# A change to a kernel

A Trainium2 kernel in raw Bass. Each change is traced through the code before it is run; then its result is given, and at the end why.

## The inputs

From the reference program:

~~~python
D_MODEL = 1024
BATCH = 1
SEQ = 256
DEPTH = 1
HEAD_DIM = 64
MIX_WIDTH = D_MODEL
FOX_WIDTH = MIX_WIDTH // 2
SB_WIDTH = MIX_WIDTH - FOX_WIDTH
N_FOX_HEADS = FOX_WIDTH // HEAD_DIM
N_SB_HEADS = SB_WIDTH // HEAD_DIM
IN_PROJ_WIDTH = 3 * FOX_WIDTH + 3 * SB_WIDTH + N_FOX_HEADS
Q_BLOCK = 128
N_MEM = 256
N_XATTN_HEADS = 4
XATTN_HEAD_DIM = D_MODEL // N_XATTN_HEADS
N_GROUPS = 4
EXPERTS_PER_GROUP = 4
N_EXPERTS = N_GROUPS * EXPERTS_PER_GROUP
TOP_K_IN_GROUP = 2
D_FF_EXPERT = D_MODEL // 4
EPS = 1e-6
DEPTH_2 = 2
GRID_W = 64
CTX_LEN = 256
GROUP_W = D_MODEL // N_GROUPS
A_HEADS = GROUP_W // HEAD_DIM
A_KV_HEADS = A_HEADS // 2
A_WINDOW = 128
BLK = 128
CONV_CH = GROUP_W
CONV_K = 31
C_HEADS = GROUP_W // HEAD_DIM
C_QK_DIM = HEAD_DIM // 2
C_V_DIM = HEAD_DIM
D_HEADS = GROUP_W // HEAD_DIM
NA_KH = 8
NA_KW = 16
FFN_HIDDEN = -(-8 * D_MODEL // (3 * 256)) * 256
IN_WIDTH = sum(PROJ_SIZES)
SPLIT_IDX = tuple(int(v) for v in np.cumsum(PROJ_SIZES)[:-1])
def setup_inputs(seed=0):
    out = dict(first_inputs(seed))
    for name, value in second_inputs(seed + 1).items():
        if name != "x":
            out[name + "_2"] = value
    return out
def setup_inputs(seed=0):
    import zlib
    import numpy as np
    out = dict(_drawn_inputs(seed))
    spreads = {}
    factors = {'norm_fox_out': 2.826,
     'norm_sb_out': 2.811,
     'norm_xattn': 8.0,
     'norm_mem': 8.0,
     'norm_ffn': 3.066,
     'b_router_group': 195.369,
     'b_router_expert': 6.523,
     'attn_sink_2': 34.484,
     'conv_b_2': 8.0,
     'conv_ln_g_2': 10.114,
     'conv_ln_b_2': 50.886,
     'diff_lq1_2': 8.0,
     'diff_lk1_2': 8.0,
     'diff_lq2_2': 7.302,
     'diff_lk2_2': 8.0,
     'diff_subln_g_2': 11.863,
     'na_rpb_2': 44.591,
     'norm_final': 7.928,
     'norm2_g_2': 3.949}
    for name, (base, spread) in spreads.items():
        noise = np.random.default_rng([zlib.crc32(name.encode()), seed]).standard_normal(out[name].shape)
        drawn = base * np.exp(spread * noise) if base else spread * noise
        out[name] = __import__('jax').numpy.asarray(drawn.astype(out[name].dtype))
    for name, factor in factors.items():
        out[name] = (out[name] * factor).astype(out[name].dtype)
    return out
~~~

## The kernel

This version passes the check below. Parts that the changes do not touch are left out, as marked.

~~~python
from contextlib import ExitStack
import numpy as np
import concourse.bass as bass
from concourse import mybir
F32 = mybir.dt.float32
F32R = mybir.dt.float32r
BF16 = mybir.dt.bfloat16
ACT = mybir.ActivationFunctionType
ALU = mybir.AluOpType
AX = mybir.AxisListType
P = 128
D = 1024
KC = D // P
S = 256
ST = S // P
# ... lines 16 to 18 left out
HD = 64
X_HEADS = 4
GROUPS, PER_GROUP = 4, 4
EXPERTS = GROUPS * PER_GROUP
D_EXP = 256
# ... lines 24 to 30 stand in the diff
LAST_PASS = [FIRST_PASS[e] + len(RANK_TILES[rank]) - 1 for e, rank in enumerate(EXPERT_RANKS)]
LAST_OF_TILE = [max(p for p, (_, t) in enumerate(PASSES) if t == tile) for tile in range(SLOT_TILES)]
FIRST_OF_TILE = [min(p for p, (_, t) in enumerate(PASSES) if t == tile) for tile in range(SLOT_TILES)]
LAYERS = 2
GRID_W = 64
# ... lines 36 to 42 left out
W_IN2 = 2560
W2_ORDER = [2, 3, 0, 1, 4, 5, 6, 7, 8, 9]
CONV_FROM = 3
VALUES_AT = 8
NEG = -1e30
# ... lines 48 to 53 stand in the diff
HIGH_SLOTS = 3
ACT_EXP_LN = 6
ACT_SILU = 18
ACT_SIGMOID = 2
VEC_ROWS = [("norm_mix", 8), ("norm_xattn", 8), ("norm_mem", 8), ("norm_ffn", 8), ("norm_final", 8),
# ... lines 59 to 93 left out
        at = np.arange(P) % half
# ... lines 95 to 105 left out
    at, off = {}, 0
    for name, a in parts.items():
        at[name] = (off, a.shape[1])
# ... lines 109 to 118 left out
    def mark(self, key, by=1):
        self.n += by
        self.counts[key] = self.n
        return self.sem, by
    def at(self, key):
        return self.sem, self.counts.get(key, 1)
def weight_tiles(a):
    def cut(w, r0, rows, c0, cols):
        return w[r0:r0 + rows, c0:c0 + cols].rearrange("(k p) c -> p k c", p=P)
    tiles = []
    def add(name, w, r0, rows, c0, cols=TILE_C):
        tiles.append((name, cut(w, r0, rows, c0, cols), rows // P, cols))
    def planned(phase, step=0):
        return ADA_PLAN.get((phase, step), [])
    def ada(items):
# ... lines 134 to 138 left out
        for step in range(11):
# ... lines 140 to 146 left out
    for step in range(11):
# ... lines 148 to 150 left out
    for step in range(8):
# ... lines 152 to 157 left out
            tiles.append((("down", PASSES[p - 1][0]), None, D_EXP // P, D))
# ... lines 159 to 163 left out
        for step in range(60):
# ... lines 165 to 183 left out
ADA_PLAN = {}
# ... lines 185 to 189 left out
        for step in steps:
# ... lines 191 to 196 left out
_plan_ada("gap", 7, range(8))
# ... lines 198 to 205 left out
def mixer_program(nc, a, out, counts):
    tiles = weight_tiles(a)
    tile_at = {t[0]: i for i, t in enumerate(tiles)}
    split_names = [t[0] for t in tiles if t[0][0] != "ada"]
    split_at = {n: i for i, n in enumerate(split_names)}
# ... lines 211 to 217 stand in the diff
        held[slot] = name
    first_expert, last_expert = tile_at["gate", 0], tile_at["down", EXPERTS - 1]
    def leaves(r):
        name = tiles[r][0]
        if name[0] in ("gate", "up"):
# ... lines 223 to 230 stand in the diff
    for r, (name, *_) in enumerate(tiles):
        if r == first_expert:
            free_from.update({RAW_SLOTS + i: -0.5 for i in range(MORE_SLOTS)})
        slot = min((i for i in free_from if i < RAW_SLOTS or name[0] in ("gate", "up")), key=lambda i: (free_from[i], i))
        raw_slot.append(slot)
        raw_before.append(held.get(slot))
        free_from[slot], held[slot] = leaves(r), name
    with ExitStack() as ctx:
# ... lines 239 to 262 left out
        work = sb("work", [P, 4096])
# ... lines 264 to 314 left out
        gates = work[:, G0:G0 + 2 * EXPERTS].rearrange("p (t e) -> p t e", t=ST)
# ... lines 316 to 326 left out
        raw_loaded = [signal(f"raw_loaded{i}") for i in range(RAW_SLOTS + MORE_SLOTS)]
# ... lines 328 to 332 left out
        dve_step = signal("dve_step")
        pool_step = signal("pool_step")
# ... lines 335 to 341 left out
        order_ready = signal("order_ready")
# ... lines 343 to 387 left out
        pool_done = signal("pool_done")
# ... lines 389 to 393 left out
        dve_misc = signal("dve_misc")
# ... lines 395 to 441 left out
        def group(name, banks=1):
# ... lines 443 to 472 left out
        for l in range(LAYERS):
            for stream in MIX_STREAMS[l]:
# ... lines 475 to 479 left out
                for h in range(0, 4, 2):
                    for t in range(ST):
                        waiting = []
                        for x in (h, h + 1):
# ... lines 484 to 489 left out
                            mix_units[l].append(dict(subs=subs, parts=parts, now=waiting if x > h else [],
                                                     group=("C", l, stream), last=x == 3 and t == 1))
# ... lines 492 to 587 left out
        class Step:
            def __init__(self, eng, sig):
                self.eng, self.sig = eng, sig
            def ready(self, ins):
                sem, by = self.sig.mark(self.sig.n + 1)
                ins.then_inc(sem, by)
                self.eng.wait_ge(sem, self.sig.n)
# ... lines 595 to 601 left out
        def more_slot(slot):
            i = slot - RAW_SLOTS
            loads = proj[:, i * KC * 2 * S:(i + 1) * KC * 2 * S].rearrange("p (k c) -> p k c", k=KC)
            return loads[:, :, 0:S], (hid_hi, hid_lo)[i][:, :, 0:S]
        def raw_chunks(r):
            slot = raw_slot[r]
            return raw[:, slot, :].rearrange("p (k c) -> p k c", k=KC) if slot < RAW_SLOTS else more_slot(slot)[0]
        def lo_chunks(r):
            slot = raw_slot[r]
            return w_lo[:, slot, :].rearrange("p (k c) -> p k c", k=KC) if slot < RAW_SLOTS else more_slot(slot)[1]
        def load_first_pair(sp):
            for half in range(2):
                for kind in ("gate", "up"):
                    r = tile_at[kind, 0]
                    ks = slice(half * KC // 2, (half + 1) * KC // 2)
                    sem = raw_loaded[raw_slot[r]].mark((kind, 0), 16) if half else first_loaded.mark(kind, 16)
                    sp.dma_start(raw_chunks(r)[:, ks, :], expert_weights(sp, (kind, 0))[:, ks, :]).then_inc(*sem)
        def load_tiles(sp, first, last):
# ... lines 620 to 625 stand in the diff
                    sp.wait_ge(*gathered.at((KC - 1, 1)))
                if name == ("gate", 0):
                    sp.wait_ge(*tile_used.at(raw_before[tile_at["up", 0]]))
                    sp.wait_ge(*order_ready.at("order"))
                    load_first_pair(sp)
                elif name == ("up", 0):
                    pass
                elif name[0] in ("gate", "up"):
                    sp.dma_start(raw_chunks(r), expert_weights(sp, name)).then_inc(*loaded.mark(name, 16))
                else:
                    dst = raw[:, slot, 0:k * cols].rearrange("p (k c) -> p k c", k=k)
                    if name[0] == "down":
                        sp.dma_start(dst, expert_weights(sp, name)).then_inc(*loaded.mark(name, 16))
                    elif name[0] == "win2" and name[2] == 0:
                        for h in range(4):
                            c0 = (h % 2) * P + (h // 2) * HD
                            sp.dma_start(dst[:, :, c0:c0 + HD], view[:, :, h * HD:(h + 1) * HD])\
                              .then_inc(*loaded.mark(name, 16))
                    else:
                        sp.dma_start(dst, view).then_inc(*loaded.mark(name, 16))
# ... lines 646 to 655 left out
        def act_feed(act, name, ahead=2):
            for i in range(act_fed[0], feed_end(name, ahead)):
# ... lines 658 to 660 left out
                act.wait_ge(*raw_loaded[raw_slot[r]].at(name))
# ... lines 662 to 708 left out
        def pe_mixed(pe, l):
# ... lines 710 to 717 left out
            for m in (1, 0):
                cs = slice(m * P, (m + 1) * P)
                for i, c in enumerate(MIXED_CHUNKS[l]):
                    if m == 1 and c == 6:
                        pe.wait_ge(*dve_out.at(("group", ("D", l, 0))))
# ... lines 723 to 763 left out
        def pe_ada(pe, names, step=0):
            for name in names:
                b = ADA_BATCH[name]
                members = ADA_BATCHES[b]["names"]
                i = members.index(name)
                r = tile_at["ada", *name]
                pe.wait_ge(*raw_loaded[raw_slot[r]].at(("ada", *name)))
                if i == 0 and b > 0:
                    pe.wait_ge(*ada_done.at(b - 1))
                w = raw_chunks(r)
                for c in range(KC):
                    part = c % ADA_PARTS
                    last = pe.matmul(ada_sum(b, slice(part * ADA_ROWS, (part + 1) * ADA_ROWS)),
                                     cond[:, c, C0 - 2 * i:C0 - 2 * i + ADA_ROWS], w[:, c, :],
                                     start=i == 0 and c < ADA_PARTS, stop=ends_batch(name) and c >= KC - ADA_PARTS,
                                     skip_group_check=True)
                last.then_inc(*tile_used.mark(("ada", *name)))
                if ends_batch(name):
                    ada_turn_left.append((b, step))
# ... lines 783 to 790 left out
        def act_ada(act, names):
            for name in names:
                if ends_batch(name):
                    b = ADA_BATCH[name]
                    act.wait_ge(*tile_used.at(("ada", *name)))
                    if b > 0:
                        act.wait_ge(*ada_turned.at(b - 1))
                    act.activation(ada_sums, ada_sum(b), ACT.Copy).then_inc(*ada_copied.mark(b))
        def dve_ada(dve, names):
            for name in names:
                if ends_batch(name):
# ... lines 802 to 806 left out
                    dve.tensor_tensor(mod[:, l, 2 * j:2 * (j + n), :].rearrange("p (i m) s -> p m i s", m=2),
                                      ada_columns(b).rearrange("p m (i s) -> p m i s", s=2),
                                      bias.unsqueeze(3).broadcast_to([P, 2, n, 2]), ALU.add).then_inc(*ada_done.mark(b))
        def ada_planned(phase, step=0):
            return ADA_PLAN.get((phase, step), [])
        def act_norm_squares(act, name, after, parts=(0, 1)):
# ... lines 813 to 926 left out
        def wide(name):
            kind, l = name
            w = S if name in (("n1", 0), ("n2", 1)) else 2 * S
            order = [(0,), (1,)] if name == ("n1", 1) else [(0, 1)] if w > S else [(0,)]
# ... lines 931 to 1076 left out
        def pe_attention(pe, units, fill):
            ring, first = score_ring(units[0]), units[0]["s"][0]
            for i in range(len(units) + 3):
                if i < len(units):
# ... lines 1081 to 1088 left out
                    for n in range(len(unit["subs"][0]["extra"])):
                        for s, sc in zip(unit["s"], unit["subs"]):
                            left, right, c0, width = sc["extra"][n]
# ... lines 1092 to 1106 left out
                if i >= 3 and units[i - 3]["now"]:
# ... lines 1108 to 1110 left out
                    if g["no"] >= g["banks"]:
                        emptied = by_no[g["no"] - g["banks"]]
                        pe.wait_ge(*act_out.at(("group", emptied)))
                        if emptied[0] in ("cross", "A", "D"):
                            pe.wait_ge(*dve_out.at(("group", emptied)))
# ... lines 1116 to 1151 left out
        def dve_attention(dve, units, fill=lambda i: None):
            own = Step(dve, dve_step)
            for i in range(len(units) + 3):
# ... lines 1155 to 1185 left out
                if i >= 3 and units[i - 3]["last"] and units[i - 3]["group"][0] in ("cross", "A", "D"):
                    g = units[i - 3]["group"]
                    dve.wait_ge(*act_out.at(("group", g)))
                    hi, lo, o = group_target(g)
                    dve.tensor_tensor(lo, o, hi.bitcast(F32), ALU.subtract).then_inc(*dve_out.mark(("group", g)))
                fill(i)
        def group_target(g):
            o = bank[groups[g]["bank"]][:, :].rearrange("p (c t) -> p c t", c=2)
            if g[0] == "cross":
                c0, t0 = 2 * g[1], 0
            else:
                c0, t0 = {"A": 0, "D": 6}[g[0]], g[2] * S
            return xn_hi[:, c0:c0 + 2, t0:t0 + S], xn_lo[:, c0:c0 + 2, t0:t0 + S], o
        def act_group_out(act, g):
            if g[0] == "fox":
                act.activation(aux[:, 2 * g[1]:2 * g[1] + 2, :], bank[groups[g]["bank"]][:, :], ACT.Copy)\
                   .then_inc(*act_out.mark(("group", g)))
            elif g[0] == "C":
                act.wait_ge(*xn_ready.at(("subln", 0, 1) if g[1:] == (0, 0) else ("n1", g[1])))
                act.activation(sq[:, 6:8, :], bank[groups[g]["bank"]][:, :], ACT.Copy)\
                   .then_inc(*act_out.mark(("group", g)))
            else:
                hi, _, o = group_target(g)
                act.activation(hi, o, ACT.Copy).then_inc(*act_out.mark(("group", g)))
        PAIRS = FOX_H // 2
        def pe_stick(pe, fill):
            for i in range(PAIRS + 2):
# ... lines 1213 to 1223 left out
                if 1 <= i < PAIRS + 1:
                    for h in (2 * i - 2, 2 * i - 1):
                        z, sp = z_bank(h), sb_sp(h)
# ... lines 1227 to 1348 left out
        def plan_subln(l, step, s, turn):
# ... lines 1350 to 1353 left out
            def squares(act):
                act.wait_ge(*act_out.at(("group", ("C", l, s))))
# ... lines 1356 to 1384 left out
            def low(dve):
                dve.wait_ge(*xhi_ready.at((name, 0)))
                dve.tensor_tensor(lo, y, hi.bitcast(F32), ALU.subtract).then_inc(*xn_ready.mark(name))
# ... lines 1388 to 1395 left out
        def plan_layernorm(l, step):
# ... lines 1397 to 1399 left out
            columns = wide_r[:, 0:blocks], wide_t[:, 0:blocks]
# ... lines 1401 to 1454 left out
            def low(dve):
                dve.wait_ge(*xhi_ready.at(name))
                dve.tensor_tensor(lo, d, hi.bitcast(F32), ALU.subtract).then_inc(*xn_ready.mark(name))
# ... lines 1458 to 1478 left out
        def act_tile(act, name):
# ... lines 1480 to 1482 left out
            one = pair[0][:, :]
# ... lines 1484 to 1551 left out
        def act_silu(act, gate, i, n):
            act.wait_ge(*tile_used.at(gate))
# ... lines 1554 to 1559 left out
            last.then_inc(*act_out.mark(gate))
# ... lines 1561 to 1567 left out
        def act_hidden_high(act, key, i, n, before=None):
# ... lines 1569 to 1579 left out
        def dve_gated(dve, up, key, n):
            dve.wait_ge(*act_out.at((up[0].replace("up", "gate"),) + up[1:]))
            dve.wait_ge(*tile_used.at(up))
            dve.wait_ge(*act_misc.at(("hidden", key - 2) if key >= EXPERTS + 2 else ("expert hidden", key - 2 + len(PASSES) - EXPERTS)))
# ... lines 1584 to 1587 left out
            last.then_inc(*dve_out.mark(up))
        EARLY = 4
# ... lines 1590 to 1593 left out
        HIDDEN_SLOTS = 4
        def hidden_slot(p):
            c0 = 2 * (p % HIDDEN_SLOTS)
# ... lines 1597 to 1615 left out
        def act_pair_high(act, e, half):
            if e == 0 and half == 0:
                act.wait_ge(*first_loaded.at("up"))
                for n in pair_names(0):
                    act.wait_ge(*tile_used.at(high_before[n]))
            else:
                for n in pair_names(e):
                    act.wait_ge(*raw_loaded[raw_slot[tile_at[n]]].at(n))
            if e > 0:
                act.wait_ge(*(tile_used.at(("gate", e - 1)) if half else pair_half_used.at(e - 1)))
# ... lines 1626 to 1633 left out
        def pe_pair(pe, p, chunks):
            e, tile = PASSES[p]
            x_hi, x_lo = slot_rows(tile)
            o = expert_bank(p)[:, :].rearrange("p (m f) -> p m f", m=2)
            for c in chunks:
                if c == 0 and p == 0:
                    pe.wait_ge(*gathered_high.at(KC - 1))
                    pe.wait_ge(*gathered_low.at(KC - 1))
                if c % EARLY == 0 and p == FIRST_PASS[e]:
                    pe.wait_ge(*pair_lo_ready.at((e, c // EARLY)))
                cols = slice(c * TILE_C, (c + 1) * TILE_C)
                hi, lo = w_hi[:, 0:2, cols], side_by_side(w_lo, pair_slots(e), cols)
                pe.matmul(o, x_hi[:, c, :], hi, start=c == 0, stop=False, skip_group_check=True)
                if lo is None:
                    for m, n in enumerate(pair_names(e)):
                        pe.matmul(o[:, m, :], x_hi[:, c, :], lo_chunks(tile_at[n])[:, c, :], start=False, stop=False,
                                  skip_group_check=True)
                else:
                    pe.matmul(o, x_hi[:, c, :], lo, start=False, stop=False, skip_group_check=True)
                last = pe.matmul(o, x_lo[:, c, :], hi, start=False, stop=c == KC - 1, skip_group_check=True)
                if c == EARLY - 1 and p == LAST_PASS[e]:
                    last.then_inc(*pair_half_used.mark(e))
                if c == KC - 1:
                    last.then_inc(*tile_used.mark(("pair", p)))
                    if p == LAST_PASS[e]:
                        tile_used.counts["gate", e] = tile_used.counts["up", e] = tile_used.n
# ... lines 1660 to 1667 left out
        def act_expert_silu(act, p):
            tile = PASSES[p][1]
            act.wait_ge(*tile_used.at(("pair", p)))
            if p == 0:
                act.wait_ge(*slot_gates_ready.at("gates"))
            if p >= 2:
                act.wait_ge(*dve_misc.at(("expert gated", p - 2)))
            act.activation(expert_silu(p), expert_bank(p)[:, 0:TILE_C], ACT.Silu,
                           scale=slot_gates[:, tile, EXPERTS:EXPERTS + 1]).then_inc(*act_out.mark(("gate", p)))
        def dve_expert_gated(dve, p):
            tile, column = PASSES[p][1], gate_column(p)
            dve.wait_ge(*act_out.at(("gate", p)))
# ... lines 1680 to 1682 left out
        def act_expert_hidden(act, p):
            act.wait_ge(*hidden_turned.at(p))
            if p >= HIDDEN_SLOTS:
                act.wait_ge(*tile_used.at(("down pass", p - HIDDEN_SLOTS)))
            act.activation(hidden_slot(p)[0], turned_hidden(p), ACT.Copy).then_inc(*act_misc.mark(("expert hidden", p)))
        def dve_expert_hidden(dve, p):
            dve.wait_ge(*act_misc.at(("expert hidden", p)))
            hi, lo = hidden_slot(p)
            dve.tensor_tensor(lo, turned_hidden(p), hi.bitcast(F32), ALU.subtract).then_inc(*dve_misc.mark(("expert hidden", p)))
        def pe_down(pe, p, between=lambda: None):
# ... lines 1693 to 1713 left out
            last.then_inc(*tile_used.mark(("down pass", p)))
# ... lines 1715 to 1730 left out
        def pe_picks_turned(pe):
            pe.wait_ge(*slot_gates_ready.at("gates"))
# ... lines 1733 to 1748 left out
        def pe_scatter_early(pe):
# ... lines 1750 to 1753 left out
            last.then_inc(*scattered.mark("early"))
# ... lines 1755 to 1783 left out
        def pe_gather(pe):
            pe.wait_ge(*rows_high.at(3))
            pe.wait_ge(*rows_low.at(3))
            pe.wait_ge(*dve_misc.at("pick slots"))
            for c in range(KC):
                for i, v in enumerate((hid_hi, hid_lo)):
                    n = 2 * c + i
                    if c >= 3:
                        pe.wait_ge(*(gathered_low if i else gathered_high).at(c - 3))
                    for t in range(ST):
# ... lines 1794 to 1801 stand in the diff
                act.activation(hid_hi[:, c, S:S + P], src[:, S:SLOTS], ACT.Copy).then_inc(*gathered_high.mark(c))
        def dve_gathered(dve):
            for c in range(KC):
                src = gather_bank(2 * c + 1)
# ... lines 1806 to 1808 left out
        scratch = work[:, 3072:3072 + 400]
        R = lambda a, n, inner: scratch[:, a - 128:a - 128 + n].rearrange("p (t x) -> p t x", t=ST)
        logits = scratch[:, 0:40].rearrange("p (t x) -> p t x", t=ST)
        g_exp, g_max, g_sum = R(170, 8, 1), scratch[:, 40:42], scratch[:, 58:60]
        e_diff, e_exp = scratch[:, 288:290], scratch[:, 290:292]
        token_new = scratch[:, 320:322]
        token_rstd, bias_all = scratch[:, 298:300], scratch[:, 300:320]
        order_scratch = work[:, 1024:2048]
        below, ranks = order_scratch[:, 4:20], order_scratch[:, 20:24]
        in_rank, rank_parts = order_scratch[:, 24:40], order_scratch[:, 40:56]
        rank_group = order_scratch[:, 56:60]
        order = order_scratch[:, 60:64].bitcast(mybir.dt.int32)
        count_keys, count_parts = order_scratch[:, 0:4], order_scratch[:, 64:80]
        rank_counts, rank_base = order_scratch[:, 80:84], order_scratch[:, 84:88]
        base_parts, group_base = order_scratch[:, 88:104], order_scratch[:, 104:108]
        places, token_slot = order_scratch[:, 108:116], order_scratch[:, 116:118]
        rank_terms, token_rank = order_scratch[:, 120:152], order_scratch[:, 152:160]
        own_gates, gate_columns = order_scratch[:, 160:168], order_scratch[:, 168:202]
        slot_gates = order_scratch[:, 208:208 + SLOT_TILES * (EXPERTS + 1)].rearrange("p (i e) -> p i e", i=SLOT_TILES)
        group_ones = R(200, 8, 1)
# ... lines 1829 to 1835 stand in the diff
            act.activation(e_exp, e_diff, ACT.Exp).then_inc(*act_misc.mark("expert exp"))
        def token_wide(v, n):
            return v.unsqueeze(2).broadcast_to([P, ST, n])
        def first_of_max(dve, own, v, top, n, rank, score, best, onehot):
            own.ready(dve.tensor_tensor(score, v, token_wide(top, n), ALU.is_equal))
            own.ready(dve.tensor_tensor(score, score, const(rank).unsqueeze(1).broadcast_to([P, ST, n]), ALU.mult))
            own.ready(dve.tensor_reduce(best, score, AX.X, ALU.max))
            return dve.tensor_tensor(onehot, score, token_wide(best, n), ALU.is_equal)
        def dve_router_groups(dve):
            own = Step(dve, dve_step)
# ... lines 1846 to 1848 left out
            for t in range(ST):
                ins = dve.scalar_tensor_tensor(out=logits[:, t, :], in0=bank[6][:, t * 20:t * 20 + 20],
                                               scalar=token_rstd[:, t:t + 1], in1=bias_all, op0=ALU.mult, op1=ALU.add)
            own.ready(ins)
            lg = logits[:, :, 0:GROUPS]
            own.ready(dve.tensor_reduce(g_max, lg, AX.X, ALU.max))
            first_of_max(dve, own, lg, g_max, GROUPS, "rank_g", R(190, 8, 1), scratch[:, 70:72], group_ones)\
                .then_inc(*dve_misc.mark("group one"))
        def pe_counts(pe):
            pe.wait_ge(*dve_misc.at("group one"))
# ... lines 1859 to 1864 left out
        def dve_slots(dve):
# ... lines 1866 to 1868 left out
            down = lambda v: v.unsqueeze(2).broadcast_to([P, GROUPS, GROUPS])
# ... lines 1870 to 1874 left out
            own.ready(dve.tensor_reduce(ranks, square(below), AX.X, ALU.add))
            own.ready(dve.tensor_tensor(square(in_rank), along(ranks), down(rank_const), ALU.is_equal))
            own.ready(dve.tensor_tensor(square(rank_parts), square(in_rank), along(rank_const), ALU.mult))
            own.ready(dve.tensor_reduce(rank_group, square(rank_parts), AX.X, ALU.add))
            dve.tensor_scalar(order, rank_group, -1.0, float(GROUPS), ALU.mult, ALU.add).then_inc(*order_ready.mark("order"))
            own.ready(dve.tensor_tensor(square(count_parts), square(in_rank), along(TOTALS), ALU.mult))
            own.ready(dve.tensor_reduce(rank_counts, square(count_parts), AX.X, ALU.add))
            dve.tensor_scalar(rank_base[:, 1:2], rank_counts[:, 0:1], -1.0, float(P), ALU.mult, ALU.max)
            own.ready(dve.tensor_scalar(rank_base[:, 3:4], rank_counts[:, 2:3], -1.0, float(S), ALU.mult, ALU.add))
            own.ready(dve.tensor_tensor(square(base_parts), in_rank.rearrange("p (r g) -> p g r", r=GROUPS), along(rank_base),
                                        ALU.mult))
            own.ready(dve.tensor_reduce(group_base, square(base_parts), AX.X, ALU.add))
            by_token = lambda v: v.rearrange("p (t g) -> p t g", t=ST)
            own.ready(dve.tensor_tensor(by_token(places), group_base.unsqueeze(1).broadcast_to([P, ST, GROUPS]),
                                        by_token(COUNTS), ALU.subtract))
            own.ready(dve.tensor_tensor(by_token(places), by_token(places), group_ones, ALU.mult))
            own.ready(dve.tensor_reduce(token_slot, by_token(places), AX.X, ALU.add))
# ... lines 1892 to 1947 stand in the diff
                    last = pe.matmul(SLOT_GATES[:, tile * n:(tile + 1) * n],
                                     pick_slots[:, t, tile * P:(tile + 1) * P].bitcast(F32), gate_columns[:, t * n:(t + 1) * n],
                                     start=tile == t == 0, stop=t == ST - 1, skip_group_check=True)
            last.then_inc(*counted.mark("gates"))
        def dve_slot_gates(dve):
            dve.wait_ge(*counted.at("gates"))
            dve.tensor_copy(slot_gates, SLOT_GATES.rearrange("p (i e) -> p i e", i=SLOT_TILES))\
               .then_inc(*slot_gates_ready.mark("gates"))
# ... lines 1956 to 1959 left out
        def pe_router_chunks(pe, c0):
            if c0 == 0:
                pe.wait_ge(*dve_misc.at("router weights"))
            pe.wait_ge(*dve_out.at(("xo", c0 // 2)))
# ... lines 1964 to 1973 left out
        def pe_forget(pe):
            pe.wait_ge(*pool_done.at("wf"))
# ... lines 1976 to 1985 left out
        def dve_forget(dve):
            own = Step(dve, dve_step)
            dve.wait_ge(*act_misc.at("forget"))
            dve.wait_ge(*pool_done.at("constants"))
# ... lines 1990 to 2026 left out
        def dve_glu(dve, l):
            ns, n = (2, 2 * S) if l == 0 else (1, S)
            dve.wait_ge(*act_misc.at(("glu", l)))
            dve.wait_ge(*pool_done.at(("pads", l)))
# ... lines 2031 to 2180 left out
        def act_tables(act, which):
            act.add_instruction(mybir.InstLoadActFuncSet(name=nc.get_next_instruction_name(), act_func_set_id=which,
                                                         ins=[], outs=[]))
# ... lines 2184 to 2187 left out
        def _(sp):
# ... lines 2189 to 2193 left out
            sp.wait_ge(*nat_loaded.at("x"))
            load_tiles(sp, 1, 2)
            sp.wait_ge(*nat_half_loaded.at("x"))
            load_tiles(sp, 2, RAW_SLOTS)
            sp.dma_start(cst[:, FIRST_CONST:], a["constants"][:, FIRST_CONST:]).then_inc(*cst_rest_loaded.mark("cst", 16))
            for i, (n, loaded) in enumerate((("mem", nat1_loaded), ("ctx_2", nat2_loaded))):
                sp.dma_start(nat[:, 1 + i], a[n][0].rearrange("(t p) d -> p t d", p=P)).then_inc(*loaded.mark(n[0:3], 16))
            load_tiles(sp, RAW_SLOTS, len(tiles))
            for t in range(ST):
                for h in range(2):
                    sp.wait_ge(*(act_misc, dve_misc)[h].at(("output", t)))
                    sp.dma_start(out[0, t * P:(t + 1) * P, h * 512:(h + 1) * 512], output(t, h))\
                      .then_inc(*out_stored.mark(("output", t, h), 16))
            sp.wait_ge(*out_stored.at(("output", ST - 1, 1)))
        @block.gpsimd
        def _(pool):
            own = Step(pool, pool_step)
            own.ready(pool.memset(rows[:, :, :], 0.0))
            pool.memset(cond[:, :, :], 0.0).then_inc(*pool_done.mark("cond"))
# ... lines 2213 to 2218 left out
            pool.memset(cT[:, :, :], 0.0).then_inc(*pool_done.mark("constants"))
            load_vectors(pool, rows2_loaded, VEC_ROWS[:6])
            pool.wait_ge(*raw_loaded[raw_slot[tile_at["win", 1]]].at(("win", 1)))
            pool.wait_ge(*pool_done.at("constants"))
# ... lines 2223 to 2232 left out
            pool.dma_start(wr[:, :, 0:GROUPS], a["w_router_group"][0].rearrange("(k p) c -> p k c", p=P))\
                .then_inc(*setup_loaded.mark("wr1", 16))
            pool.dma_start(wr[:, :, GROUPS:], a["w_router_expert"][0].rearrange("(k p) c -> p k c", p=P))\
                .then_inc(*setup_loaded.mark("wr2", 16))
            pool.dma_start(bias_row[:, 0:GROUPS], a["b_router_group"][:, :]).then_inc(*setup_loaded.mark("br1", 16))
            pool.dma_start(bias_row[:, GROUPS:], a["b_router_expert"][:, :]).then_inc(*setup_loaded.mark("br2", 16))
            setup_loaded.counts["all"] = setup_loaded.n
# ... lines 2240 to 2245 stand in the diff
                for h in range(4):
                    for t in range(ST):
                        for half in range(2):
                            r = 2 * t + half
# ... lines 2250 to 2258 left out
                pool.memset(conv_in[:, :, :, :], 0.0).then_inc(*pool_done.mark(("pads", l)))
                pool.wait_ge(*bias_loaded.at((l, 3, 1, 1)))
                v = aux[:, :, :].rearrange("p u (r c) -> p (u r) c", r=4)
                pool.tensor_tensor(v, v, const("columns").unsqueeze(1).broadcast_to([P, 32, GRID_W]), ALU.add)\
                    .then_inc(*pool_done.mark(("bias", l)))
# ... lines 2264 to 2266 left out
        def _(pe):
            zeros = cond[:, :, :].rearrange("p k c -> p (k c)")
            pe.wait_ge(*pool_done.at("cond"))
# ... lines 2270 to 2291 left out
            pe.wait_ge(*act_out.at(("group", ("fox", 1))))
# ... lines 2293 to 2310 left out
            pe_attention(pe, cross_units, lambda i: pe_ada(pe, ada_planned("cross", i), i))
            pe.wait_ge(*dve_out.at(("group", ("cross", 3))))
# ... lines 2313 to 2317 left out
            pe_ada(pe, ada_planned("gap", 0))
            pe_router_chunks(pe, KC - 2)
            pe_ada(pe, ada_planned("gap", 1))
            pe_token_moment(pe)
            pe_rows_turned(pe, 3)
# ... lines 2323 to 2352 stand in the diff
                    pe_down(pe, p - 1)
            pe_scatter_last(pe)
            pe_final_moments(pe)
            pe_ada(pe, ada_planned(("norm", "n1", 0)))
            pe.wait_ge(*xn_ready.at(("n1", 0, 1)))
            for l in range(LAYERS):
# ... lines 2359 to 2365 left out
                for place, j in list(enumerate(W2_ORDER))[2:]:
# ... lines 2367 to 2369 left out
                    if place == 3:
                        pe.wait_ge(*ada_done.at(ada_batch(*ada_planned(("norm", "n1", l), 3 * l)[-1])))
# ... lines 2372 to 2378 left out
                pe.wait_ge(*pool_done.at(("bias", l)))
# ... lines 2380 to 2421 left out
        def _(act):
# ... lines 2423 to 2430 left out
            act.wait_ge(*pool_step.at(1))
# ... lines 2432 to 2434 left out
            act.wait_ge(*pool_done.at("constants"))
# ... lines 2436 to 2476 left out
            act.wait_ge(*dve_misc.at("lambda sums"))
            act.activation(lexp, lsum, ACT.Exp).then_inc(*act_misc.mark("lambda"))
            def cross_fill(act, i):
                act_ada(act, ada_planned("cross", i - 1))
# ... lines 2481 to 2483 left out
            for j in range(4):
                act_feed(act, ("xo", j), min(2, 3 - j))
                act_late(act, ("ffn",), j, ("xo", j))
                if j > 0:
# ... lines 2488 to 2501 stand in the diff
                if p < len(PASSES):
                    e = PASSES[p][0]
# ... lines 2504 to 2510 stand in the diff
                    act_expert_silu(act, p)
                    if follows:
                        act_pair_high(act, follows, 1)
# ... lines 2514 to 2525 stand in the diff
                    if p == LAST_OF_TILE[tile] + 2:
                        act_y_high(act, tile)
            act_feed(act, ("down", EXPERTS - 1), 2)
            act_y_high(act, 2)
            act_tables(act, ACT_EXP_LN)
# ... lines 2531 to 2535 left out
            for l in range(LAYERS):
                if l == 1:
                    act_wide_guess(act, ("n1", 1))
                    act_ada(act, ada_planned(("norm", "n1", 1), 3))
# ... lines 2540 to 2589 left out
        def _(dve):
# ... lines 2591 to 2617 left out
            dve.wait_ge(*pool_done.at("constants"))
# ... lines 2619 to 2639 left out
            ins.then_inc(*dve_misc.mark("lambda sums"))
# ... lines 2641 to 2673 left out
            def cross_fill(dve, i):
                dve_ada(dve, ada_planned("cross", i - 2))
# ... lines 2676 to 2684 left out
                if j > 0:
                    dve_rows_low(dve, j - 1)
            for r, base in ((0, 0.0), (2, float(S))):
                own.ready(dve.memset(rank_base[:, r:r + 1], base))
# ... lines 2689 to 2703 stand in the diff
                if p < len(PASSES):
                    e = PASSES[p][0]
# ... lines 2706 to 2712 stand in the diff
                        dve_pair_low(dve, follows, 1)
                    if p == FIRST_PASS[e] and e > 0:
                        dve_fed[0] = split_at["down", e]
                        dve_feed(dve, ("down", e), 1 if e == EXPERTS - 1 else 0)
# ... lines 2717 to 2725 stand in the diff
                        dve_y_low(dve, tile)
            dve_y_low(dve, 2)
            for i in range(4):
                x = xT[:, 2 * i:2 * i + 2, 0:S]
# ... lines 2730 to 2732 left out
            for l in range(LAYERS):
# ... lines 2734 to 2737 left out
                for place, j in enumerate(W2_ORDER):
                    dve_tiles(dve, [("win2", l, j)], False)
                    if place == 2:
                        dve_ada(dve, ada_planned(("norm", "n1", l), 3 * l))
# ... lines 2742 to 2808 left out
~~~

## The check

Each version is built for the chip and then run in the instruction-level simulator with its race detector on. The run must end, and the outputs must be finite and agree with the reference within bounds. A version can fail by a data race, a semaphore race, a deadlock, NaN or inf, wrong values, a read of memory that it has not written, or a refusal by the build. The simulator fills memory that was never written with NaN and refuses most reads of bytes that still belong to an earlier tile.

## Change 1, to the kernel above

~~~diff
--- before.py
+++ after.py
@@ -24,7 +24,7 @@
 SLOT_TILES = 3
 SLOTS = SLOT_TILES * P
 RANK_TILES = ((0, 1), (1,), (2,), (2,))
-EXPERT_RANKS = (0, 1, 0, 2, 0, 3, 0, 1, 2, 1, 3, 1, 2, 3, 2, 3)
+EXPERT_RANKS = (0, 1, 1, 0, 2, 2, 0, 1, 1, 0, 2, 2, 3, 3, 3, 3)
 EXPERT_AT = [(rank, EXPERT_RANKS[:e].count(rank)) for e, rank in enumerate(EXPERT_RANKS)]
 PASSES = [(e, tile) for e, rank in enumerate(EXPERT_RANKS) for tile in RANK_TILES[rank]]
 FIRST_PASS = [[e for e, _ in PASSES].index(e) for e in range(len(EXPERT_RANKS))]
@@ -48,6 +48,7 @@
 MASKED = -2.0 ** 100
 RAW_SLOTS = 5
 MORE_SLOTS = 2
+LOADS_AHEAD = 3
 ADA_ROWS = 32
 ADA_MOST = 8
 ADA_PARTS = P // ADA_ROWS
@@ -211,7 +212,7 @@
     high_slot, high_before, n, held = {}, {}, 0, {}
     for name in split_names:
         if name[0] in ("gate", "up", "down"):
-            slot, n = ("gate", "up", "down").index(name[0]), 0
+            slot, n = ("gate", "up", "down").index(name[0]) if name != ("down", EXPERTS - 1) else 0, 1
         else:
             slot, n = n % HIGH_SLOTS, n + 1
         high_slot[name], high_before[name] = slot, held.get(slot)
@@ -223,8 +224,6 @@
             return LAST_PASS[name[1]] + 0.6
         if name[0] == "down":
             return LAST_PASS[name[1]] + 2
-        if ("ada",) + ADA_PLAN["gap", 7][0] == name:
-            return 1.8
         return r - first_expert - 1 if r < first_expert else len(PASSES) + r - last_expert
     raw_slot, raw_before, held = [], [], {}
     free_from = {i: i - len(tiles) for i in range(RAW_SLOTS)}
@@ -620,6 +619,8 @@
             for r, (name, view, k, cols) in list(enumerate(tiles))[first:last]:
                 slot = raw_slot[r]
                 loaded = raw_loaded[slot]
+                if first_expert + LOADS_AHEAD <= r <= last_expert:
+                    sp.wait_ge(*raw_loaded[raw_slot[r - LOADS_AHEAD]].at(tiles[r - LOADS_AHEAD][0]))
                 if raw_before[r]:
                     sp.wait_ge(*tile_used.at(raw_before[r]))
                 elif slot >= RAW_SLOTS:
@@ -1794,8 +1795,8 @@
                         rows = v[:, t * 4 + c // 2, (c % 2) * P:(c % 2 + 1) * P]
                         last = pe.matmul(gather_bank(n), rows, pick_slots[:, t, :], start=t == 0, stop=t == 1)
                     last.then_inc(*gathered.mark((c, i)))
-        def act_gathered(act):
-            for c in range(KC):
+        def act_gathered(act, c0, c1):
+            for c in range(c0, c1):
                 src = gather_bank(2 * c)
                 act.wait_ge(*gathered.at((c, 0)))
                 act.activation(xn_hi[:, c, 0:S], src[:, 0:S], ACT.Copy)
@@ -1829,7 +1830,7 @@
         COUNTS, TOTALS = bank[6][:, 72:80], bank[6][:, 80:84]
         SLOT_GATES = bank[6][:, 128:128 + SLOT_TILES * (EXPERTS + 1)]
         def act_router_groups(act):
-            act.wait_ge(*dve_misc.at("group logits"))
+            act.wait_ge(*pool_done.at("group logits"))
             act.activation(g_exp, g_exp, ACT.Exp).then_inc(*act_misc.mark("group exp"))
         def act_router_experts(act):
             act.wait_ge(*dve_misc.at("expert logits"))
@@ -1892,56 +1893,65 @@
             for t in range(ST):
                 ins = dve.tensor_scalar(pick_slots[:, t, :], const("slot_numbers"), token_slot[:, t:t + 1], None, ALU.is_equal)
             ins.then_inc(*dve_misc.mark("pick slots"))
-        def dve_router_experts(dve):
+        e_one, e_two = R(284, 32, 1), R(384, 32, 1)
+        e_in, e_rest, e_score = R(216, 32, 1), R(316, 32, 1), R(250, 32, 1)
+        m1, m2 = scratch[:, 120:122], scratch[:, 220:222]
+        w1, w2, total = scratch[:, 294:296], scratch[:, 296:298], scratch[:, 292:294]
+        def dve_router_first(dve):
             own = Step(dve, dve_step)
-            lg, le = logits[:, :, 0:GROUPS], logits[:, :, GROUPS:]
-            dve.tensor_tensor(g_exp, lg, token_wide(g_max, GROUPS), ALU.subtract).then_inc(*dve_misc.mark("group logits"))
-            e_one, e_two = R(284, 32, 1), R(384, 32, 1)
             pen = R(208, 8, 1)
             own.ready(dve.tensor_scalar(pen, group_ones, -1.0, -NEG, ALU.add, ALU.mult))
-            inner = scratch[:, 88:120].rearrange("p (t g x) -> p t g x", t=ST, g=GROUPS)
-            own.ready(dve.tensor_tensor(inner, le.rearrange("p t (g x) -> p t g x", g=GROUPS),
+            own.ready(dve.tensor_tensor(e_in.rearrange("p t (g x) -> p t g x", g=GROUPS),
+                                        logits[:, :, GROUPS:].rearrange("p t (g x) -> p t g x", g=GROUPS),
                                         pen.unsqueeze(3).broadcast_to([P, ST, GROUPS, PER_GROUP]), ALU.add))
-            e_in = R(216, 32, 1)
-            m1, m2 = scratch[:, 120:122], scratch[:, 220:222]
             own.ready(dve.tensor_reduce(m1, e_in, AX.X, ALU.max))
-            own.ready(first_of_max(dve, own, e_in, m1, EXPERTS, "rank_e", R(250, 32, 1), scratch[:, 154:156], e_one))
-            rest = scratch[:, 188:220]
-            own.ready(dve.scalar_tensor_tensor(out=rest, in0=scratch[:, 156:188], scalar=2 * NEG, in1=scratch[:, 88:120],
-                                               op0=ALU.mult, op1=ALU.add))
-            own.ready(dve.tensor_reduce(m2, R(316, 32, 1), AX.X, ALU.max))
-            own.ready(first_of_max(dve, own, R(316, 32, 1), m2, EXPERTS, "rank_e", R(350, 32, 1), scratch[:, 254:256], e_two))
+        def dve_router_second(dve):
+            own = Step(dve, dve_step)
+            own.ready(first_of_max(dve, own, e_in, m1, EXPERTS, "rank_e", e_score, scratch[:, 154:156], e_one))
+            own.ready(dve.scalar_tensor_tensor(out=e_rest, in0=e_one, scalar=2 * NEG, in1=e_in, op0=ALU.mult, op1=ALU.add))
+            own.ready(dve.tensor_reduce(m2, e_rest, AX.X, ALU.max))
             dve.tensor_tensor(e_diff, m2, m1, ALU.subtract).then_inc(*dve_misc.mark("expert logits"))
-        def dve_router_gates(dve):
+            own.ready(first_of_max(dve, own, e_rest, m2, EXPERTS, "rank_e", R(350, 32, 1), scratch[:, 254:256], e_two))
+        def dve_router_shares(dve):
             own = Step(dve, dve_step)
-            tt = lambda o, x, y, op: own.ready(dve.tensor_tensor(o, x, y, op))
-            e_one, e_two = R(284, 32, 1), R(384, 32, 1)
             dve.wait_ge(*act_misc.at("group exp"))
             own.ready(dve.tensor_reduce(g_sum, g_exp, AX.X, ALU.add))
-            w1, w2, total = scratch[:, 294:296], scratch[:, 296:298], scratch[:, 292:294]
             dve.wait_ge(*act_misc.at("expert exp"))
-            own.ready(dve.tensor_scalar(total, e_exp, 1.0, None, ALU.add))
-            tt(total, total, g_sum, ALU.mult)
+            own.ready(dve.scalar_tensor_tensor(out=total, in0=e_exp, scalar=1.0, in1=g_sum, op0=ALU.add, op1=ALU.mult))
             own.ready(dve.reciprocal(w1, total))
-            tt(w1, w1, token_rstd, ALU.mult)
-            tt(w2, w1, e_exp, ALU.mult)
+            own.ready(dve.tensor_tensor(w1, w1, token_rstd, ALU.mult))
+            dve.tensor_tensor(w2, w1, e_exp, ALU.mult).then_inc(*dve_misc.mark("shares"))
+        def pool_router(pool):
+            own = Step(pool, pool_step)
+            tt = lambda o, x, y, op: own.ready(pool.tensor_tensor(o, x, y, op))
+            pool.wait_ge(*dve_misc.at("group one"))
+            pool.tensor_tensor(g_exp, logits[:, :, 0:GROUPS], token_wide(g_max, GROUPS), ALU.subtract)\
+                .then_inc(*pool_done.mark("group logits"))
+            columns = gate_columns.rearrange("p (t e) -> p t e", t=ST)
+            own.ready(pool.tensor_copy(columns[:, :, EXPERTS], token_rstd))
+            pool.wait_ge(*order_ready.at("order"))
+            terms = rank_terms.rearrange("p (t r g) -> p t r g", t=ST, r=GROUPS)
+            tt(terms, group_ones.unsqueeze(2).broadcast_to([P, ST, GROUPS, GROUPS]),
+               in_rank.rearrange("p (r g) -> p r g", r=GROUPS).unsqueeze(1).broadcast_to([P, ST, GROUPS, GROUPS]), ALU.mult)
+            sums = order_scratch[:, 264:264 + 2 * ST * GROUPS]
+            rank_sums = sums.rearrange("p (t r g) -> p t r g", t=ST, g=2)
+            tt(rank_sums, terms[:, :, :, 0:2], terms[:, :, :, 2:4], ALU.add)
+            rank_by_token = token_rank.rearrange("p (t r) -> p t r", t=ST)
+            tt(rank_by_token.unsqueeze(3), rank_sums[:, :, :, 0:1], rank_sums[:, :, :, 1:2], ALU.add)
+            pool.wait_ge(*dve_misc.at("shares"))
             tt(e_one, e_one, token_wide(w1, EXPERTS), ALU.mult)
             tt(e_two, e_two, token_wide(w2, EXPERTS), ALU.mult)
             tt(gates, e_one, e_two, ALU.add)
+            pair_sums = sums.rearrange("p (t x) -> p t x", t=ST)
+            tt(pair_sums, gates[:, :, 0:8], gates[:, :, 8:16], ALU.add)
             own_by_token = own_gates.rearrange("p (t x) -> p t x", t=ST)
-            own.ready(dve.tensor_reduce(own_by_token, gates.rearrange("p t (g x) -> p t x g", g=GROUPS), AX.X, ALU.add))
-            terms = rank_terms.rearrange("p (t r g) -> p t r g", t=ST, r=GROUPS)
-            tt(terms, group_ones.unsqueeze(2).broadcast_to([P, ST, GROUPS, GROUPS]),
-               in_rank.rearrange("p (r g) -> p r g", r=GROUPS).unsqueeze(1).broadcast_to([P, ST, GROUPS, GROUPS]), ALU.mult)
-            rank_by_token = token_rank.rearrange("p (t r) -> p t r", t=ST)
-            own.ready(dve.tensor_reduce(rank_by_token, terms, AX.X, ALU.add))
-            columns = gate_columns.rearrange("p (t e) -> p t e", t=ST)
-            dve.tensor_tensor(columns[:, :, 0:EXPERTS].rearrange("p t (r x) -> p t r x", r=GROUPS),
-                              rank_by_token.unsqueeze(3).broadcast_to([P, ST, GROUPS, PER_GROUP]),
-                              own_by_token.unsqueeze(2).broadcast_to([P, ST, GROUPS, PER_GROUP]), ALU.mult)
-            dve.tensor_copy(columns[:, :, EXPERTS], token_rstd).then_inc(*dve_misc.mark("gate columns"))
+            tt(own_by_token, pair_sums[:, :, 0:4], pair_sums[:, :, 4:8], ALU.add)
+            pool.tensor_tensor(columns[:, :, 0:EXPERTS].rearrange("p t (r x) -> p t r x", r=GROUPS),
+                               rank_by_token.unsqueeze(3).broadcast_to([P, ST, GROUPS, PER_GROUP]),
+                               own_by_token.unsqueeze(2).broadcast_to([P, ST, GROUPS, PER_GROUP]), ALU.mult)\
+                .then_inc(*pool_done.mark("gate columns"))
         def pe_slot_gates(pe):
-            pe.wait_ge(*dve_misc.at("gate columns"))
+            pe.wait_ge(*pool_done.at("gate columns"))
             n = EXPERTS + 1
             for tile in range(SLOT_TILES):
                 for t in range(ST):
@@ -2240,6 +2250,7 @@
             pool.wait_ge(*wf_loaded.at("all"))
             pool.tensor_copy(wf[:, :, HD:F_ROWS], wf[:, :, 0:FOX_H]).then_inc(*pool_done.mark("wf"))
             pool_stick(pool)
+            pool_router(pool)
             for l in range(LAYERS):
                 if l == 1:
                     pool.wait_ge(*scores_ready.at(last_d_unit))
@@ -2323,30 +2334,29 @@
             for step in range(2, 5):
                 pe_ada(pe, ada_planned("gap", step), step)
             pe_counts(pe)
-            pe_gather(pe)
             for step in range(5, 7):
                 pe_ada(pe, ada_planned("gap", step), step)
+            pe_gather(pe)
+            pe_ada(pe, ada_planned("gap", 7), 7)
             for p in range(len(PASSES) + 1):
-                early = KC if p == 1 else EARLY
                 if p < len(PASSES):
-                    pe_pair(pe, p, range(early))
-                if p == 1:
-                    pe_slot_gates(pe)
-                    pe_ada(pe, ada_planned("gap", 7), 7)
+                    pe_pair(pe, p, range(EARLY))
                 if 0 < p < len(PASSES):
                     pe_hidden_turned(pe, p - 1)
-                if p == 2:
+                if p == 1:
                     pe_ada_turn_left(pe, 7)
-                if p == 4:
+                if p == 5:
                     pe.wait_ge(*ada_done.at(ada_batch(*ada_planned("gap", 7)[-1])))
                     pe_norm(pe, ("n1", 0, 1))
-                if p == 5:
+                if p == 6:
                     pe.wait_ge(*rstd_ready.at(("n1", 0, 1)))
                     pe_picks_turned(pe)
                 if p == len(PASSES) - 1:
                     pe_scatter_early(pe)
                 if p < len(PASSES):
-                    pe_pair(pe, p, range(early, KC))
+                    pe_pair(pe, p, range(EARLY, KC))
+                if p == 0:
+                    pe_slot_gates(pe)
                 if p == len(PASSES) - 1:
                     pe_down(pe, p - 1, lambda: pe_hidden_turned(pe, len(PASSES) - 1))
                 elif p > 0:
@@ -2488,14 +2498,17 @@
                     act_rows_high(act, j - 1)
             act_columns_guess(act, ("ffn",), token_moment, token_rstd)
             act_rows_high(act, 3)
-            act_gathered(act)
+            act_gathered(act, 0, 2)
+            act_router_groups(act)
+            act_gathered(act, 2, KC)
             act_pair_high(act, 0, 0)
+            act_router_experts(act)
             act_pair_high(act, 0, 1)
-            act_router_groups(act)
+            act_tables(act, ACT_SILU)
+            for step in range(8):
+                act_ada(act, ada_planned("gap", step))
             act_fed[0] = split_at["down", 0]
             act_feed(act, ("down", 0), 0)
-            act_router_experts(act)
-            act_tables(act, ACT_SILU)
             for p in range(len(PASSES) + 1):
                 if p > 0:
                     act_expert_hidden(act, p - 1)
@@ -2504,7 +2517,7 @@
                     follows = e + 1 if p == LAST_PASS[e] and e < EXPERTS - 1 else None
                     if follows:
                         act_pair_high(act, follows, 0)
-                    if p == 4:
+                    if p == 5:
                         act_tables(act, ACT_EXP_LN)
                         act_guess(act, ("n1", 0, 1), CONTEXT_MOMENT)
                         act_tables(act, ACT_SILU)
@@ -2514,12 +2527,9 @@
                     if p == FIRST_PASS[e] and e > 0:
                         act_fed[0] = split_at["down", e]
                         act_feed(act, ("down", e), 1 if e == EXPERTS - 1 else 0)
-                if p == 0:
-                    for step in range(8):
-                        act_ada(act, ada_planned("gap", step))
-                if p == 1:
+                if p == 3:
                     act_norm_squares(act, ("n1", 0, 1), [])
-                if p == 5:
+                if p == 6:
                     act_picks(act)
                     act_norm_high(act, ("n1", 0, 1))
                 for tile in range(2):
@@ -2689,15 +2699,16 @@
             dve_columns_rstd(dve, ("ffn",), token_moment, token_rstd, token_new)
             dve_router_groups(dve)
             dve_rows_low(dve, 3)
+            dve_router_first(dve)
             dve_slots(dve)
             dve_gathered(dve)
+            dve_router_second(dve)
             dve_pair_low(dve, 0, 0)
+            dve_router_shares(dve)
             dve_pair_low(dve, 0, 1)
-            dve_router_experts(dve)
+            dve_slot_gates(dve)
             dve_fed[0] = split_at["down", 0]
             dve_feed(dve, ("down", 0), 0)
-            dve_router_gates(dve)
-            dve_slot_gates(dve)
             for p in range(len(PASSES) + 1):
                 if p > 0:
                     dve_expert_hidden(dve, p - 1)
@@ -2706,7 +2717,7 @@
                     follows = e + 1 if p == LAST_PASS[e] and e < EXPERTS - 1 else None
                     if follows:
                         dve_pair_low(dve, follows, 0)
-                    if p == 4:
+                    if p == 5:
                         dve_norm_scale(dve, ("n1", 0, 1))
                     dve_expert_gated(dve, p)
                     if follows:
@@ -2717,9 +2728,10 @@
                 if p == 2:
                     for step in range(8):
                         dve_ada(dve, ada_planned("gap", step))
+                if p == 4:
                     amps(0, 0)
                     dve_norm_sum(dve, ("n1", 0, 1))
-                if p == 5:
+                if p == 6:
                     dve_norm_low(dve, ("n1", 0, 1))
                 for tile in range(2):
                     if p == LAST_OF_TILE[tile] + 2:
~~~

### Trace

1. Hunks in order.
 - `EXPERT_RANKS` is reordered, so `PASSES`, `LAST_OF_TILE` and `FIRST_OF_TILE` change.
 - `LOADS_AHEAD` is added.
 - The high slot of ("down", 15) becomes 0, and the next split tile starts at slot 1.
 - The 1.8 lifetime of the gap 7 ada tile goes.
 - `load_tiles` gains a wait on `raw_loaded` of tile r-3.
 - `act_gathered` takes a range.
 - `act_router_groups` waits on `pool_done`.
 - Router work on DVE is split into three parts, and the gate arithmetic goes to `pool_router`, with `sums` at `order_scratch` 264.
 - `pe_slot_gates` waits on `pool_done`.
 - PE, ACT and DVE loops move slot gates, ada gap 7, the context norm and picks.

2. Passes, by hand. e0 gives p0 (tile 0) and p1 (tile 1); e1 p2; e2 p3; e3 p4, p5; e4 p6 (tile 2); e5 p7; e6 p8, p9; e7 p10; e8 p11; e9 p12, p13; e10 to e15 p14 to p19. Each rank still has four experts and there are 20 passes. `LAST_OF_TILE` is 12, 13, 19 and `FIRST_OF_TILE` is 0, 1, 6. The y work of tiles 0 and 1 falls at p 14 and 15, before `pe_scatter_early` at 19. The old first pass of tile 2 was 5. Norm moves from p 4 to 5 and picks from 5 to 6, so each keeps its distance from `pe_down` of tile 2's first pass, at loop trip 7.

3. High slots. Does ("down", 15) overwrite gate 15 while PE reads `w_hi[:, 0:2]`? `high_before` is ("gate", 15), and its count is set at pass 19's last matmul. ACT feeds it at p == 19 after `act_expert_silu(act, 19)`, which waits for ("pair", 19). The next tile takes slot 1 (held by up 15), the one after slot 2 (held by down 14), then slot 0 (held by down 15). Each is named in `held`. The operand lines of `pe_down` are left out, so its slot lookup is not visible.

4. Loads. At r = `first_expert` + 3 the wait is on ("gate", 0), which `load_first_pair` marks on its raw slot. At later r it names a load that SP issued three tiles before. That load needs nothing SP issues later, so there is no cycle. Could the slot's semaphore already carry a later load? SP is the issuer and tile r-3 is recent, so any reload would come later in SP's own order and behind `tile_used`.

5. Raw slots. Gap 7's lifetime is now `r - first_expert - 1`, a negative number, below the -0.5 of the extra slots. Its slot is available to the early expert tiles behind `sp.wait_ge(*tile_used.at(raw_before[r]))`. PE now uses that tile right after `pe_gather`, before pass 0, and does not need an expert tile for it. ACT reaches `act_pair_high(act, 0, 0)` after all gathered copies, which PE feeds before gap 7. No circle.

6. Ada order. Can `pe_ada(..., "gap", 7)` wait for `ada_done.at(b - 1)` of a gap batch that DVE closes only at p == 2? The earlier place, PE p == 1, also stood before DVE's p == 2, whose `dve_expert_hidden(dve, 1)` needs PE's turn of pass 1 at trip 2. Such a dependence would already have been a cycle, and the plan is unchanged. ACT's copies now precede pass 0 and need only PE's gap work. The turn at PE p == 1 needs those copies. DVE's `dve_ada` at p == 2 follows.

7. ACT, Pool and DVE at the router. Pool: wait "group one", write `g_exp`, mark "group logits". ACT: two gathered columns, which need "pick slots", then wait "group logits". DVE marks "group one" before `dve_slots`, so neither waits on the other. PE's gather stalls at c = 3 only for `gathered_high` of c 0, which ACT has issued. DVE marks "expert logits" before `dve_pair_low(0, 0)`. ACT does pair high (0, 0), then `act_router_experts`; DVE does pair low (0, 0), then shares. Forward only.

8. Gate chain. DVE: shares, pair low (0, 1), then `dve_slot_gates`. PE: `pe_pair` of pass 0 for all eight chunks needs pair low (0, 0) and (0, 1), both before the DVE wait on "gates". PE then waits `pool_done` "gate columns", which needs "shares". ACT meets "slot_gates_ready" only at silu 0. Closed.

9. Memory of the router. In `scratch`: e_in 88:120, m1 120:122, e_score 122:154, best 154:156, e_one 156:188, e_rest 188:220, m2 220:222, score two 222:254, best two 254:256, e_two 256:288, e_diff 288:290, e_exp 290:292, total 292:294, w1 294:296, w2 296:298. All disjoint. `e_one` and `e_two` are finished with `own.ready` before "shares", and w1 too, while w2 carries the mark. `sums` is 264:280, and `slot_gates` ends at 208 + 51 = 259. `rank_terms` 120:152 and `gate_columns` 168:202 stay clear.

10. Pool instructions. All operands are in `work`, so none is in PSUM. The Trainium skill's GPSIMD page says consecutive Pool instructions are no barrier between cores; every dependent step here is behind `own.ready` all the same. The first write, `g_exp`, is signalled to ACT. `in_rank` is settled before "order", because DVE awaited it. Shapes: `terms` [P,2,4,4], halves [P,2,4,2] into `rank_sums`, 16 columns; then [P,2,4,1].

11. Values. `pair_sums` adds groups 0+2 and 1+3, and the second add merges them, which equals the former reduce over g. `(e_exp + 1) * g_sum` equals the two former steps. `e_rest` is `e_one * 2NEG + e_in`, as before. Slot columns follow `EXPERT_AT`, recomputed from the same table.

12. Early Pool write. `columns[:, :, EXPERTS]` is now written right after "group one", at `work` 1024 + 184 and 1024 + 201. Could ACT or PE still read older data there? DVE writes `rank_base` in the same area before this point, and "group one" comes behind all the router chunks. The earlier users of that range are left out.

13. Bank 6. `pe_slot_gates` writes columns 128 to 178 with a start. DVE's reads of COUNTS precede "pick slots", which PE awaited in `pe_gather`. Pass 0 is complete before it rather than both passes, so any bank PE holds is one held there before.

14. Norm. ACT squares at the end of p 3, DVE sum at p 4, PE norm at p 5 after `ada_done`, ACT guess and DVE scale at p 5, PE picks at p 6 after rstd. Each waits on a step placed no later in the others' trips.

15. Weighing. No printed line shows a fault. The riskiest new access is Pool's gate arithmetic on tiles DVE wrote; `pool.wait_ge(*dve_misc.at("shares"))` and `pe.wait_ge(*pool_done.at("gate columns"))` close it. The residue is in unseen buffer placements, where a race would be the likeliest form. The forecast is a pass.

Verdict before the run: it passes the check (chance of passing: 75 in 100).

### Result

The version failed with a data race.

~~~text
RaceCondition: Single-core race (core 0)
READ(work) without proper synchronization with prior op WRITE(work) which is DVE instruction #259, but this READ is only synchronized with DVE instructions through #258.
Prior Instruction I-13605 : DVE TensorTensor wait:S[dve_step]>=68 out=[dt.float32@work_set+3144:[[4096, 128], [1, 8]]] in=[dt.float32@work_set+3134:[[4096, 128], [1, 8]], dt.float32@work_set+3142:[[4096, 128], [1, 2], [0, 4]]] op=AluOpType.is_equal  update:S[dve_misc]++1
Current Instruction I-13608 : DVE TensorScalarPtr out=[dt.float32@work_set+3152:[[4096, 128], [1, 8]]] in=[dt.float32@work_set+3144:[[4096, 128], [1, 8]], -1, 1000000000000000000000000000000] op0=AluOpType.add reverse0=False op1=AluOpType.mult reverse1=False apply_transpose=False is_tensor_scalar_addr=False is_scalar_tensor_tensor=False is_tensor_tensor_scan=False negate_second_output=False  update:S[dve_step]++1
~~~

## Trying a fix

I-13605 is the `is_equal` that ends `first_of_max`: it writes `group_ones`, which is `R(200, 8, 1)`, or `work` 3072 + 72 = 3144, and increments only `dve_misc`, as "group one". Its `dve_step` >= 68 is its own wait on `best`. I-13608 is the `pen` instruction: it reads 3144 and writes 3152, and DVE is synchronized only through #258, one short of #259. The change set this off with `dve_router_first(dve)` placed before `dve_slots(dve)`. The old reader of `group_ones` came after `dve_slots`, whose left-out head likely waits for PE's counts, which follow "group one". A completion wait must stand before `pen`. Putting it inside `dve_router_first` keeps the new order; the printed Pool and PE readers already have one.

~~~diff
--- before.py
+++ after.py
@@ -1901,4 +1901,5 @@
             own = Step(dve, dve_step)
             pen = R(208, 8, 1)
+            dve.wait_ge(*dve_misc.at("group one"))
             own.ready(dve.tensor_scalar(pen, group_ones, -1.0, -NEG, ALU.add, ALU.mult))
             own.ready(dve.tensor_tensor(e_in.rearrange("p t (g x) -> p t g x", g=GROUPS),
~~~

The wait covers instruction #259, so `pen` reads finished `group_ones`. DVE has already issued that increment and it needs nothing later, so no deadlock arises from the wait, and no count or space changes. The later printed router steps use `own.ready` or a cross-engine wait. What remains is a fault the race hid: `sums` at `work` 1288, bank 6 after pass 0, or ACT's earlier ada copies, all resting partly on left-out lines. A pass is more likely than not. Chance of passing: 70 in 100.

The patched version passed the check.

The run confirms the missing order: with the wait on "group one" in place the check passes, and the patch cures the fault. It keeps the new placement of the router code and gives up only the chance for `pen` to issue before `group_ones` is complete. The patched version was not run on a chip. For the cause, the try rests on left-out lines only for the head of `dve_slots`, and says likely there. Its words "The old reader of `group_ones` came after `dve_slots`" hold for the penalty, but not for every old reader: `dve_slots` itself reads `group_ones` in its second `places` step, behind several `own.ready` waits.

## Why change 1 failed

A `then_inc` orders only what waits for it, and DVE's own later read is no exception. Before the change, the penalty came after `dve_slots`, whose printed `own.ready` steps wait for DVE instructions issued after the write of `group_ones`; the left-out head of `dve_slots` likely waits for PE's counts as well. The Trainium skill's VectorE page says DRAIN does not make a same-engine read-after-write safe, but one intervening DVE op removed the stale read in measurement; `dve_rows_low(dve, 3)` likely supplies such ops, so harm on a chip is unclear.

The trace in hindsight. The forecast of the trace was wrong. Step 9 tested the new router code for overlapping ranges and for `own.ready` on `e_one`, `e_two` and `w1`, but omitted `pen` and the read of `group_ones`. Step 7 followed "group one" only to Pool: "DVE marks "group one" before `dve_slots`, so neither waits on the other." It did not ask what DVE does between them, where `dve_router_first` now stands. A mark was taken as enough for the marking engine too. Step 7 also said that PE's gather stalls at c = 3 only for `gathered_high` of c 0; the printed loop waits for `gathered_low` there as well, and from c = 5 on for ACT copies that now follow `act_router_groups`, though this had no part in the race.

Step 15's "No printed line shows a fault" was false. The printed code showed the gap: `own.ready` waits after the instruction it wraps, not before it, so the one around `pen` could not cover the read of `group_ones`.

Step 15 named Pool's gate arithmetic as the riskiest access, and that one is closed by its waits. The patched version, which differs by one wait, passed, so the moves that steps 2 to 6 and 10 to 14 weighed raised no further failure in the check.

To carry over. When DVE code is moved ahead of a block that contains waits, on its own steps or on another engine, check each first read of a result whose producer only marked a semaphore for others. A `then_inc` without a wait on the same engine does not order that engine's own later read.
